# A hybrid state-space and differential-attention layer with a gated feed-forward block

A Trainium2 kernel in raw Bass, and a series of changes to it. Each change is traced through the code, then its result is given.

SP streams the weight matrices, apart from the dt columns of `w_in`, through the four-slot ring `w_raw`. ACT rounds each unit into `w_hi`, DVE writes the remainder into `w_lo`, and PE forms three products per tile into the two PSUM accumulators `acc`. The semaphores `raw_in`, `hi_ready`, `lo_ready` and `mm_done` pass a unit from engine to engine, and `acc_free` returns an accumulator to PE. Attention heads and state-space groups are worked between the units of a chunk through the PSUM tensor `side`, each step with its own counting semaphore. GpSimd computes the reciprocal square roots and adds the state-space mask, and at the end DVE fills the two halves of `out_row`, which SP stores.

## The inputs

The reference program's inputs, by name, type and shape:

~~~text
x: float32 [1, 256, 2048]
mix_norm_w: float32 [1, 2048]
w_in: float32 [1, 2048, 20544]
conv_w: float32 [1, 4, 6144]
conv_b: float32 [1, 6144]
dt_bias: float32 [1, 64]
a_log: float32 [1, 64]
d_skip: float32 [1, 64]
ssm_norm_w: float32 [1, 4096]
w_ssm_proj: float32 [1, 4096, 2048]
q_norm_w: float32 [1, 64]
k_norm_w: float32 [1, 64]
lambda_q1: float32 [1, 64]
lambda_k1: float32 [1, 64]
lambda_q2: float32 [1, 64]
lambda_k2: float32 [1, 64]
subln_w: float32 [1, 128]
w_attn_proj: float32 [1, 2048, 2048]
w_out: float32 [1, 2048, 2048]
ffn_norm_w: float32 [1, 2048]
w_ffn_gate: float32 [1, 2048, 5632]
w_ffn_up: float32 [1, 2048, 5632]
w_ffn_down: float32 [1, 5632, 2048]
~~~

## The kernel

This version passes the check below. Parts that the changes do not touch are left out, as marked.

~~~python
from contextlib import ExitStack, contextmanager
import concourse.bass as bass
import numpy as np
from concourse import mybir
F32 = mybir.dt.float32
F32R = mybir.dt.float32r
BF16 = mybir.dt.bfloat16
ALU = mybir.AluOpType
ACT = mybir.ActivationFunctionType
AX = mybir.AxisListType.X
P = 128
T = 256
TT = T // P
D = 2048
KD = D // P
DI = 2 * D
KI = DI // P
HS = 64
HP = 64
G = 8
HG = HS // G
NS = 128
TAPS = 4
XBC = DI + 2 * G * NS
NA = 16
DH = 64
FF = 5632
KF = FF // P
CW = 512
CT = CW // P
UK = 2
RING = 4
LEAD = 4
UPC = KD // UK
COL_Z = 0
COL_X = DI
COL_BC = COL_X + DI
COL_DT = COL_X + XBC
COL_Q = COL_DT + HS
COL_K = COL_Q + D
COL_V = COL_K + D
COL_GS = COL_V + D
COL_GA = COL_GS + D
NORM_EPS = 1e-6
SUBLN_EPS = 1e-5
LAM_INIT = 0.8 - 0.6 * float(np.exp(-0.3 * 0))
MASKED = -1e30
C_ID, C_TRI, C_MASK_SL, C_MASK_QK, C_ROPE = 0, P, 2 * P, 3 * P, 4 * P
C_ALL = C_ROPE + TT * 2 * DH
R_CONV = 2 * (XBC // P)
R_BIAS, R_MIX, R_FFN, R_SSM, R_SUB = 0, 48, 64, 80, 112
R_ALL = 113
# ... lines 53 to 68 left out
class Tally:
    def __init__(self):
        self.base, self.n = 0, 0
    def step(self, k=1):
        self.n += k
        return self.base + self.n
    def now(self, k=0):
        return self.base + self.n + k
@contextmanager
def repeat(engine, times, counts):
    before = [t.n for t, _ in counts]
    with engine.Fori(0, times) as i:
        for (t, per), n in zip(counts, before):
            t.base, t.n = i * per + n, 0
        yield i
        for t, per in counts:
            assert t.n == per, (t.n, per)
    for (t, per), n in zip(counts, before):
        t.base, t.n = 0, n + times * per
def layer(nc, x, mix_norm_w, w_in, conv_w, conv_b, dt_bias, a_log, d_skip, ssm_norm_w, w_ssm_proj,
# ... lines 89 to 91 left out
    with ctx:
        base = -(-nc.sbuf_base // 64) * 64
        def at(name, kb, shape, dtype=F32):
            return nc.alloc_sbuf_tensor_at(name, shape, dtype, offset=base + int(kb * 1024))
        def sem(name):
            return ctx.enter_context(nc.semaphore(name))
        w_raw = at("w_raw", 0, [P, RING, UK, CW])
        w_hi = at("w_hi", 16, [P, RING, UK, CW], F32R)
        w_lo = at("w_lo", 32, [P, RING, UK, CW], F32R)
        h_hi = at("h_hi", 48, [P, KD, T], F32R)
        h_lo = at("h_lo", 64, [P, KD, T], F32R)
# ... lines 103 to 112 left out
        decay_rate = at("decay_rate", 84, [P, HS])
        d_skip_b = at("d_skip_b", 84.25, [P, HS])
        dt = at("dt", 84.5, [P, TT, HS])
        dA = at("dA", 85, [P, TT, HS])
        neg_acs = at("neg_acs", 85.5, [P, TT, HS])
        small = at("small", 86, [P, 128])
        pool_constants = at("pool_constants", 86.5, [P, 6, 16])
        qk = at("qk", 87, [P, 2, NA, TT, P])
        ya_hi = at("ya_hi", 87, [P, KD, T], F32R)
        ya_lo = at("ya_lo", 103, [P, KD, T], F32R)
        v_all = at("v_all", 119, [P, TT, D])
        bc = at("bc", 135, [P, 2 * G, T])
        merge_a = at("merge_a", 151, [P, KD, T])
        sq = at("sq", 167, [P, TT, CW])
        rot_a = at("rot_a", 171, [P, TT, CW])
        rot_b = at("rot_b", 175, [P, TT, CW])
        rope = at("rope", 179, [P, 2, TT, 2, DH])
        qk_row = at("qk_row", 181, [P, 2, 2, TT, P])
        qkT = at("qkT", 185, [P, 2, T])
# ... lines 132 to 140 left out
        x_row = at("x_row", 119, [P, TT, D])
        rope_in = at("rope_in", 205, [P, TT, 2, DH])
        mask_in = at("mask_in", 206, [P, P])
        yT = at("yT", 87, [P, KI, T])
# ... lines 145 to 173 left out
        acs_dram = nc.dram_tensor("acs_scratch", (HS, T), F32, kind="Internal").ap()
        acc = [ctx.enter_context(nc.psum_tensor(f"acc{p}", [P, 2, CW], F32)) for p in range(2)]
        side = ctx.enter_context(nc.psum_tensor("side", [P, 4, CW], F32))
# ... lines 177 to 221 left out
        def _(sp):
            unit = Tally()
            def load(source, row_tile, col):
                s = unit.n
                if not (unit.n < RING and isinstance(unit.base, int)):
                    sp.wait_ge(lo_ready, unit.now(1 - RING))
                src = source[0, row_tile * P:(row_tile + UK) * P, bass.ds(col, CW)]
                sp.dma_start(w_raw[:, s % RING], src.rearrange("(k p) n -> p k n", p=P)).then_inc(raw_in[s % RING], 16)
                unit.step()
            def chunk(source, col, units=UPC):
                for u in range(units):
                    load(source, u * UK, col)
            for c in range(4):
                chunk(w_in, COL_Q + c * CW)
            for first, pairs in ((COL_K, 2), (COL_V, 2)):
                with repeat(sp, pairs, [(unit, 2 * UPC)]) as i:
                    for c in range(2):
                        chunk(w_in, i * (2 * CW) + first + c * CW)
            sp.wait_ge(qk_ready, 2 * D // CW)
            for n, first in enumerate((COL_BC, COL_GA)):
                with repeat(sp, 2, [(unit, 2 * UPC)]) as i:
                    for c in range(2):
                        for u in range(UPC):
                            if u in (4, 5):
                                a = u - 4
                                head = 8 * n + 2 * c + a
                                sp.wait_ge(qk_T, i * 4 + max(head - 1, 0))
                                src = qk[:, :, bass.ds(i * 4 + head, 1)].rearrange("p w o t d -> p w (o t) d")
                                sp.dma_start(qk_row[:, a], src).then_inc(row_in[a], 16)
                            load(w_in, u * UK, i * (2 * CW) + first + c * CW)
            with repeat(sp, 2, [(unit, 2 * UPC)]) as i:
                for c in range(2):
                    chunk(w_attn_proj, i * (2 * CW) + c * CW)
            sp.wait_ge(pv, NA)
            sp.dma_start(wdt[:], w_in[0, :, COL_DT:COL_DT + HS].rearrange("(k p) n -> p k n", p=P)).then_inc(wdt_in, 16)
            with repeat(sp, G, [(unit, 2 * UPC)]) as i:
                chunk(w_in, i * CW + COL_X)
                chunk(w_in, (i + i) * (CW // 2) + COL_Z)
            with repeat(sp, 2, [(unit, 2 * UPC)]) as i:
                for c in range(2):
                    chunk(w_in, i * (2 * CW) + COL_GS + c * CW)
            sp.wait_ge(y_T, G)
            sp.dma_start(x2[:], x[0].rearrange("(t p) d -> p t d", p=P)).then_inc(x2_in, 16)
            with repeat(sp, 2, [(unit, 4 * UPC)]) as i:
                for c in range(2):
                    chunk(w_ssm_proj, i * (2 * CW) + c * CW, 2 * UPC)
            with repeat(sp, 2, [(unit, 2 * UPC)]) as i:
                for c in range(2):
                    chunk(w_out, i * (2 * CW) + c * CW)
            with repeat(sp, FF // CW, [(unit, 2 * UPC)]) as i:
                chunk(w_ffn_gate, i * CW)
                chunk(w_ffn_up, i * CW)
            out_v = out[0].rearrange("(t p) d -> p t d", p=P)
            def store(c):
                sp.wait_ge(out_ready, c + 1)
                sp.dma_start(out_v[:, :, c * CW:(c + 1) * CW], out_row[:, c % 2]).then_inc(out_done[c % 2], 16)
            for c in range(D // CW):
                for u in range(KF // UK):
                    load(w_ffn_down, u * UK, c * CW)
                    if c and u == KF // UK // 2:
                        store(c - 1)
            store(D // CW - 1)
            for p in range(2):
                sp.wait_ge(out_done[p], 16 * D // CW // 2)
        @block.scalar
        def _(act):
            unit, own = Tally(), Tally()
            nc.scalar.dma_start(cst[:], consts[:, :3 * P]).then_inc(const_in, 16)
            nc.scalar.dma_start(mask_in[:], consts[:, C_MASK_QK:C_MASK_QK + P]).then_inc(const_in, 16)
# ... lines 291 to 294 left out
                nc.scalar.dma_start(rows[0:R_CONV, j], conv_rows[j * R_CONV:(j + 1) * R_CONV, :]).then_inc(rows_in, 16)
            for first, last, vector in ((R_BIAS, R_MIX, conv_b), (R_MIX, R_FFN, mix_norm_w), (R_FFN, R_SSM, ffn_norm_w),
                                        (R_SSM, R_SUB, ssm_norm_w), (R_SUB, R_ALL, subln_w)):
                nc.scalar.dma_start(rows[first:last, 2], vector[0].rearrange("(m p) -> m p", p=P)).then_inc(rows_in, 16)
            for n, vector in enumerate((dt_bias, a_log, d_skip, q_norm_w, k_norm_w, lambda_q1, lambda_k1, lambda_q2, lambda_k2)):
                nc.scalar.dma_start(bcast[:, n], vector[0].partition_broadcast(P)).then_inc(bcast_in, 16)
            nc.scalar.sem_inc(acc_free[0], 1)
            nc.scalar.sem_inc(acc_free[1], 1)
            def link(instruction):
                instruction.then_inc(act_step, 1)
                act.wait_ge(act_step, own.step())
            def split_hi():
                s, r = unit.n, unit.n % RING
                act.wait_ge(raw_in[r], unit.base * (16 // RING) + 16 * (s // RING + 1))
                if not (isinstance(unit.base, int) and s < RING):
                    act.wait_ge(mm_done, unit.now(1 - RING))
                nc.scalar.activation(w_hi[:, r], w_raw[:, r], ACT.Copy).then_inc(hi_ready, 1)
                unit.step()
            def chunk_done():
                act.wait_ge(mm_done, unit.now(-LEAD))
            def sums(p):
                return acc[p][:].rearrange("p b (n t) -> p (b n) t", t=T)
# ... lines 317 to 349 left out
            def conv_first_taps(c, tile, buf):
                chunk_done()
                for n in range(CT):
                    last = nc.scalar.activation(buf[:, n], sums(c)[:, n], ACT.Identity,
                                                bias=cols[:, bass.ds(tile + (R_BIAS + n), 1)],
                                                scale=taps[:, TAPS - 1, bass.ds(tile + n, 1)])
                    if n % 2:
                        last.then_inc(conv_first, 1)
            def qk_transposed(h):
                act.wait_ge(qk_T, h + 1)
                act.wait_ge(scores, h)
                nc.scalar.activation(qkT[:].rearrange("p w t -> p (w t)"), side[:, 0, :], ACT.Copy).then_inc(qkT_ready, 1)
            def head_exps(h, b):
                act.wait_ge(max_ready, h + 1)
                act.wait_ge(wts_ready, h)
                for q in range(TT):
                    cut = slice(0, P) if q == 0 else slice(P, 3 * P)
                    for m in range(2):
                        n = 32 * b + 2 * q + m
                        last = nc.scalar.activation(prob[:, m, cut], side[:, 1 + m, cut], ACT.Exp, bias=att[:, n:n + 1],
                                                    accum_out=att[:, n + 4:n + 5])
                last.then_inc(prob_ready, 1)
            def weights_transposed(h):
                act.wait_ge(wts_T, h + 1)
                act.wait_ge(pv, h)
                nc.scalar.activation(wtsT[:], side[:, 0, 0:3 * P], ACT.Copy).then_inc(wtsT_ready, 1)
            def output_hi(h):
                act.wait_ge(o_T, h + 1)
                nc.scalar.activation(ya_hi[:, bass.ds(h, 1)].rearrange("p o t -> p (o t)"), side[:, 0, 0:T], ACT.Copy,
                                     scale=small[:, 96:97]).then_inc(ya_hi_ready, 1)
            def chunk_with_heads(a):
                for u in range(UPC):
                    split_hi()
                    if u == 0:
                        qk_transposed(a)
                    if u == 1:
                        head_exps(a, 0)
                    if u == 2:
                        qk_transposed(a + 1)
                    if u == 3:
                        weights_transposed(a)
                        head_exps(a + 1, 1)
                    if u == 5:
                        weights_transposed(a + 1)
                    if u >= 6:
                        output_hi(a + (u - 6))
# ... lines 396 to 410 left out
            def tail_squares(g):
                act.wait_ge(y_gated, g + 1)
                for t in range(TT):
                    last = nc.scalar.activation(z_row[:, t], y_row[:, t], ACT.Square, accum_out=small[:, 4 + t:5 + t])
                last.then_inc(y_squared, 1)
            def x_chunk(g, head):
                for u in range(UPC):
                    split_hi()
# ... lines 419 to 490 left out
            def residual_hi(c):
                act.wait_ge(x2_T, c + 1)
                for n in range(CT):
                    k = c * CT + n
                    last = nc.scalar.activation(x2T_hi[:, k], side[:, 2:4].rearrange("p b (n t) -> p (b n) t", t=T)[:, n],
                                                ACT.Copy, scale=cols[:, R_FFN + k:R_FFN + k + 1])
                last.then_inc(x2_hi_ready, 1)
# ... lines 498 to 502 left out
            def gate_silu(i):
                act.wait_ge(gate_f_scaled, i + 1)
                nc.scalar.activation(gate_f[:], gate_f[:], ACT.Silu).then_inc(gate_f_ready, 1)
            def up_hi(i):
                act.wait_ge(a_ready, i + 1)
                nc.scalar.activation(a_hi[:, bass.ds(i * CT, CT)], up_f[:], ACT.Copy).then_inc(a_hi_ready, 1)
            def ffn_pair(i, head):
                for u in range(UPC):
                    split_hi()
# ... lines 512 to 531 left out
        def _(dve):
            unit, own = Tally(), Tally()
            def link(instruction):
                instruction.then_inc(dve_step, 1)
                dve.wait_ge(dve_step, own.step())
            def split_lo():
                r = unit.n % RING
                dve.wait_ge(hi_ready, unit.now(1))
                nc.vector.tensor_tensor(w_lo[:, r], w_raw[:, r], w_hi[:, r].bitcast(F32), ALU.subtract).then_inc(lo_ready, 1)
                unit.step()
            def chunk_done():
                dve.wait_ge(mm_done, unit.now(-LEAD))
            def sums(p):
                return acc[p][:].rearrange("p b (n t) -> p (b n) t", t=T)
# ... lines 546 to 549 left out
            for t in range(TT):
                dve.wait_ge(rstd_ready, t + 1)
                nc.vector.tensor_scalar(x_row[:, t], x_row[:, t], small[:, 2 + t:3 + t], None, ALU.mult).then_inc(x_normed, 1)
            dve.wait_ge(bcast_in, 9 * 16)
            for n in range(2):
# ... lines 555 to 586 left out
            def per_head(tile):
                return tile.rearrange("p t (h d) -> p t h d", d=DH)
            for which in range(2):
                with repeat(dve, 2, [(unit, 2 * UPC), (own, 2)]) as i:
                    for c in range(2):
# ... lines 592 to 594 left out
                        nc.vector.tensor_reduce(out=small[:, 16:32], in_=sq[:].rearrange("p t (h d) -> p (t h) d", d=DH),
                                                op=ALU.add, axis=AX).then_inc(ss_ready, 1)
                        heads, main, swapped = per_head(acc[c][:]), per_head(rot_a[:]), per_head(rot_b[:])
                        shape = [P, TT, CW // DH, DH]
# ... lines 599 to 608 left out
                        for t in range(TT):
                            src = rot_a[:, t].rearrange("p (n s d) -> p n s d", s=2, d=DH)
                            dst = qk[:, which, bass.ds(i * 8 + c * 4, 4), t].rearrange("p n (s d) -> p n s d", d=DH)
                            rstd = small[:, 48 + 8 * t:56 + 8 * t].rearrange("p (n s) -> p n s", s=2).unsqueeze(3)
                            last = nc.vector.tensor_tensor(dst, src, rstd.broadcast_to([P, 4, 2, DH]), ALU.mult)
                        last.then_inc(qk_ready, 1)
            with repeat(dve, 2, [(unit, 2 * UPC)]) as i:
# ... lines 616 to 618 left out
            def conv_other_taps(c, tile, buf, first_seen, done):
                for b in range(2):
                    dve.wait_ge(conv_first, first_seen + (b + 1))
                    for back in range(1, TAPS):
                        for n in (2 * b, 2 * b + 1):
                            last = nc.vector.scalar_tensor_tensor(
                                out=buf[:, n, back:T], in0=sums(c)[:, n, 0:T - back],
                                scalar=taps[:, TAPS - 1 - back, bass.ds(tile + n, 1)], in1=buf[:, n, back:T],
                                op0=ALU.mult, op1=ALU.add)
                        if back < TAPS - 1:
                            link(last)
                last.then_inc(conv_done, 1)
                dve.wait_ge(conv_done, done)
                nc.vector.sem_inc(acc_free[c], 1)
            def row_maxes(h, b):
                dve.wait_ge(scores, h + 1)
                n = 32 * b
                nc.vector.tensor_reduce(out=att[:, n:n + 2], in_=side[:, 1:3, 0:P], op=ALU.max, axis=AX, negate=True)
                nc.vector.tensor_reduce(out=att[:, n + 2:n + 4], in_=side[:, 1:3, P:3 * P], op=ALU.max, axis=AX,
                                        negate=True).then_inc(max_ready, 1)
            def weights(h, b):
                dve.wait_ge(prob_ready, h + 1)
                dve.wait_ge(wts_T, h)
                n = 32 * b
                link(nc.vector.reciprocal(att[:, n + 8:n + 12], att[:, n + 4:n + 8]))
                total = att[:, n + 4:n + 8].rearrange("p (q m) -> p q m", m=2)
                inverse = att[:, n + 8:n + 12].rearrange("p (q m) -> p q m", m=2)
                link(nc.vector.scalar_tensor_tensor(out=att[:, n + 12:n + 14], in0=inverse[:, :, 1], scalar=small[:, 80:81],
                                                    in1=total[:, :, 0], op0=ALU.mult, op1=ALU.mult))
                for q in range(TT):
                    cut = slice(0, P) if q == 0 else slice(P, 3 * P)
                    last = nc.vector.scalar_tensor_tensor(out=wts[:, cut], in0=prob[:, 1, cut], scalar=att[:, n + 12 + q:n + 13 + q],
                                                          in1=prob[:, 0, cut], op0=ALU.mult, op1=ALU.add)
                last.then_inc(wts_ready, 1)
            def head_output(h, b):
                dve.wait_ge(pv, h + 1)
                dve.wait_ge(o_T, h)
                n = 32 * b
                for q in range(TT):
                    last = nc.vector.tensor_scalar(o_row[:, q], side[:, 3, q * P:(q + 1) * P], att[:, n + 8 + 2 * q:n + 9 + 2 * q],
                                                   None, ALU.mult)
                link(last)
                for q in range(TT):
                    last = nc.vector.tensor_tensor_reduce(out=o_sq[:, q], in0=o_row[:, q], in1=o_row[:, q], scale=1.0, scalar=0.0,
                                                          op0=ALU.mult, op1=ALU.add, accum_out=att[:, n + 14 + q:n + 15 + q])
                last.then_inc(o_sums, 1)
            def head_normed(h, b):
                dve.wait_ge(o_rstd, h + 1)
                for q in range(TT):
                    n = 32 * b + 18 + q
                    last = nc.vector.tensor_scalar(o_row[:, q], o_row[:, q], att[:, n:n + 1], None, ALU.mult)
                last.then_inc(o_ready, 1)
            def output_lo(h):
                dve.wait_ge(ya_hi_ready, h + 1)
                nc.vector.scalar_tensor_tensor(
                    out=ya_lo[:, bass.ds(h, 1)].rearrange("p o t -> p (o t)"), in0=side[:, 0, 0:T], scalar=small[:, 96:97],
                    in1=ya_hi[:, bass.ds(h, 1)].rearrange("p o t -> p (o t)").bitcast(F32),
                    op0=ALU.mult, op1=ALU.subtract).then_inc(ya_lo_ready, 1)
            def chunk_with_heads(a):
                for u in range(UPC):
                    split_lo()
                    if u == 1:
                        row_maxes(a, 0)
                    if u == 2:
                        weights(a, 0)
                    if u == 3:
                        row_maxes(a + 1, 1)
                    if u == 4:
                        weights(a + 1, 1)
                        head_output(a, 0)
                    if u == 5:
                        head_normed(a, 0)
                    if u == 6:
                        head_output(a + 1, 1)
                        output_lo(a)
                        head_normed(a + 1, 1)
                    if u == 7:
                        output_lo(a + 1)
# ... lines 697 to 712 left out
            def tail_gated(g):
                dve.wait_ge(y_sum, g + 1)
                dve.wait_ge(skip_ready, g + 1)
                nc.vector.tensor_tensor(y_row[:], side[:, 0:2], y_row[:], ALU.add).then_inc(y_added, 1)
                dve.wait_ge(y_added, g + 1)
                dve.wait_ge(z_ready, g + 1)
                nc.vector.tensor_tensor(y_row[:], y_row[:], z_row[:], ALU.mult).then_inc(y_gated, 1)
            def tail_normed(g):
                dve.wait_ge(y_rstd, g + 1)
                for t in range(TT):
                    last = nc.vector.tensor_scalar(y_row[:, t], y_row[:, t], small[:, 8 + t:9 + t], None, ALU.mult)
                last.then_inc(y_ready, 1)
            def tail_transposed(g):
                dve.wait_ge(y_T, g + 1)
                nc.vector.tensor_tensor(yT[:, bass.ds(g * CT, CT)], side[:, 2:4].rearrange("p b (n t) -> p (b n) t", t=T),
                                        cols[:, bass.ds(g * CT + R_SSM, CT)].unsqueeze(2).broadcast_to([P, CT, T]),
                                        ALU.mult).then_inc(yT_ready, 1)
            def steps_of_dt():
# ... lines 731 to 748 left out
                nc.vector.scalar_tensor_tensor(out=dA[:], in0=dt[:], scalar=-1.0,
                                               in1=decay_rate[:].unsqueeze(1).broadcast_to([P, TT, HS]),
                                               op0=ALU.mult, op1=ALU.mult).then_inc(dA_ready, 1)
            def x_chunk(g, head):
                for u in range(UPC):
                    split_lo()
# ... lines 755 to 768 left out
            def decays(g, hf):
                dve.wait_ge(decay_exp, g * 2 + (hf + 1))
                if hf == 0:
                    dve.wait_ge(cb_ready, g + 1)
                heads = decay[:, hf * 4:hf * 4 + 4]
                nc.vector.tensor_tensor(heads, heads, cb[:].unsqueeze(1).broadcast_to([P, 4, 3 * P]), ALU.mult).then_inc(decay_ready, 1)
# ... lines 775 to 808 left out
            with repeat(dve, 2, [(unit, 4 * UPC), (own, 2)]) as i:
                for c in range(2):
# ... lines 811 to 815 left out
                    nc.vector.sem_inc(acc_free[c], 1)
                    nc.vector.tensor_tensor(m_row[:], m_row[:], merge_a[:, cut], ALU.add).then_inc(m_ready, 1)
                    dve.wait_ge(m_hi_ready, i * 2 + (c + 1))
                    nc.vector.tensor_tensor(m_lo[:, cut], m_row[:], m_hi[:, cut].bitcast(F32), ALU.subtract).then_inc(m_lo_ready, 1)
            def residual_lo(c):
                dve.wait_ge(x2_hi_ready, c + 1)
                for n in range(CT):
                    k = c * CT + n
                    last = nc.vector.scalar_tensor_tensor(
                        out=x2T_lo[:, k], in0=side[:, 2:4].rearrange("p b (n t) -> p (b n) t", t=T)[:, n],
                        scalar=cols[:, R_FFN + k:R_FFN + k + 1], in1=x2T_hi[:, k].bitcast(F32), op0=ALU.mult, op1=ALU.subtract)
                last.then_inc(x2_lo_ready, 1)
            dve.wait_ge(x2_in, 16)
            for c in range(D // CW):
# ... lines 830 to 834 left out
                cut = slice(c * CW, (c + 1) * CW)
                nc.vector.tensor_tensor(x2[:, :, cut], acc[c % 2][:], x2[:, :, cut], ALU.add).then_inc(x2_ready, 1)
                dve.wait_ge(x2_ready, c + 1)
                nc.vector.sem_inc(acc_free[c % 2], 1)
            def ffn_pair(i, head):
                for u in range(UPC):
                    split_lo()
# ... lines 842 to 858 left out
                link(nc.vector.tensor_tensor(up_f[:], sums(1), rstd, ALU.mult))
                nc.vector.sem_inc(acc_free[1], 1)
                dve.wait_ge(gate_f_ready, i + 1)
                nc.vector.tensor_tensor(up_f[:], up_f[:], gate_f[:], ALU.mult).then_inc(a_ready, 1)
# ... lines 863 to 865 left out
            ffn_pair(0, True)
            with repeat(dve, FF // CW - 1, [(unit, 2 * UPC), (own, 1)]) as i:
                ffn_pair(i + 1, False)
            for c in range(D // CW):
                final = c == D // CW - 1
                for u in range(KF // UK - (LEAD if final else 0)):
                    split_lo()
                dve.wait_ge(mm_done, unit.now(0 if final else -LEAD))
                if c >= 2:
                    dve.wait_ge(out_done[c % 2], 16)
                cut = slice(c * CW, (c + 1) * CW)
                nc.vector.tensor_tensor(out_row[:, c % 2], acc[c % 2][:], x2[:, :, cut], ALU.add).then_inc(out_ready, 1)
                dve.wait_ge(out_ready, c + 1)
                nc.vector.sem_inc(acc_free[c % 2], 1)
        @block.gpsimd
        def _(pool):
            own = Tally()
            def rsqrt(out, mean_of, sums_at, tmp, eps):
                n = sums_at.shape[1]
                nc.gpsimd.tensor_tensor(tmp, sums_at, constant[1 / mean_of][:, 0:n], ALU.mult).then_inc(pool_step, 1)
                pool.wait_ge(pool_step, own.step())
                nc.gpsimd.tensor_tensor(tmp, tmp, constant[eps][:, 0:n], ALU.add).then_inc(pool_step, 1)
                pool.wait_ge(pool_step, own.step())
                return nc.gpsimd.tensor_tensor(out, tmp, small[:, 64:64 + sums_at.shape[1]], ALU.pow)
            constant = {}
            for n, value in enumerate((1 / D, 1 / DH, 1 / (2 * DH), 1 / CW, NORM_EPS, SUBLN_EPS)):
                constant[value] = pool_constants[:, n]
                nc.gpsimd.memset(constant[value], value)
            nc.gpsimd.memset(small[:, 64:80], -0.5).then_inc(pool_step, 1)
            pool.wait_ge(pool_step, own.step())
            for t in range(TT):
                pool.wait_ge(ss_ready, t + 1)
                rsqrt(small[:, 2 + t:3 + t], D, small[:, t:t + 1], small[:, 92 + t:93 + t], NORM_EPS).then_inc(rstd_ready, 1)
            with repeat(pool, 2 * D // CW, [(own, 2)]) as i:
                pool.wait_ge(ss_ready, i + (TT + 1))
                rsqrt(small[:, 48:64], DH, small[:, 16:32], small[:, 32:48], NORM_EPS).then_inc(rstd_ready, 1)
            with repeat(pool, NA // 2, [(own, 4)]) as i:
                for b in range(2):
                    pool.wait_ge(o_sums, i * 2 + (b + 1))
                    n = 32 * b
                    rsqrt(att[:, n + 18:n + 20], 2 * DH, att[:, n + 14:n + 16], att[:, n + 16:n + 18], SUBLN_EPS).then_inc(o_rstd, 1)
            def tail(g):
                pool.wait_ge(y_squared, g + 1)
                rsqrt(small[:, 8:10], CW, small[:, 4:6], small[:, 6:8], SUBLN_EPS).then_inc(y_rstd, 1)
            def loads(g):
                for hf in range(2):
                    heads = acs_dram[bass.ds(g * HG + hf * 4, 4), :]
                    pool.dma_start(acs_b[:, hf], heads.partition_broadcast(P)).then_inc(acs_in[hf], 16)
            def group(g):
                mask = mask_sl.unsqueeze(1).broadcast_to([P, 4, P])
                for hf in range(2):
                    pool.wait_ge(acs_in[hf], g * 16 + 16)
                    nc.gpsimd.tensor_tensor(acs_m[:, hf], acs_b[:, hf, :, P:T], mask, ALU.add).then_inc(acs_masked, 1)
                    nc.gpsimd.tensor_tensor(acs_b[:, hf, :, 0:P], acs_b[:, hf, :, 0:P], mask, ALU.add).then_inc(acs_masked, 1)
                by_head = "p (h d) -> p h d"
                pool.wait_ge(xrow_ready, g + 1)
                for t in range(TT):
                    x_heads = y_row[:, t].rearrange(by_head, d=HP)
                    last = nc.gpsimd.tensor_tensor(
                        x_heads, x_heads, d_skip_b[:, bass.ds(g * HG, HG)].unsqueeze(2).broadcast_to([P, HG, HP]), ALU.mult)
                last.then_inc(skip_ready, 1)
            pool.wait_ge(acs_ready, 2)
            pool.dma_start(acs_dram[:], acsT[:]).then_inc(acs_out, 16)
            pool.wait_ge(acs_out, 16)
            loads(0)
            group(0)
            with repeat(pool, G - 1, [(own, 2)]) as i:
                pool.wait_ge(decay_exp, i * 2 + 2)
                loads(i + 1)
                tail(i)
                group(i + 1)
            tail(G - 1)
            pool.wait_ge(x2_ss, 1)
            rsqrt(small[:, 88:90], D, small[:, 86:88], small[:, 90:92], NORM_EPS).then_inc(x2_rstd, 1)
        @block.tensor
        def _(pe):
            unit, pair = Tally(), Tally()
            def rows_unit(p, k0, stat_hi, stat_lo, first, last):
                r = unit.n % RING
                pe.wait_ge(lo_ready, unit.step())
                for kk in range(UK):
                    for t in range(TT):
                        cut = slice(t * P, (t + 1) * P)
                        for n, (a, w) in enumerate(((stat_hi, w_hi), (stat_hi, w_lo), (stat_lo, w_hi))):
                            done = nc.tensor.matmul(acc[p][:, t], a[:, k0 + kk, cut], w[:, r, kk], start=first and kk == n == 0,
                                                    stop=last and kk == UK - 1 and n == 2)
                done.then_inc(mm_done, 1)
            def cols_unit(p, k0, mov_hi, mov_lo, first, last):
                r = unit.n % RING
                pe.wait_ge(lo_ready, unit.step())
                for kk in range(UK):
                    for c in range(CT):
# ... lines 958 to 962 left out
                done.then_inc(mm_done, 1)
            def chunk(kind, p, hi, lo, units=UPC, between=None):
                pe.wait_ge(acc_free[p], pair.now(1))
                for u in range(units):
                    kind(p, u * UK, hi, lo, u == 0, u == units - 1)
                    if between is not None:
                        between(u)
                if p:
                    pair.step()
            def transpose(out_at, in_):
                return nc.tensor.transpose(out_at, in_, ident)
# ... lines 974 to 991 left out
            with repeat(pe, 6, [(unit, 2 * UPC), (pair, 1)]) as i:
                for c in range(2):
                    chunk(rows_unit, c, h_hi, h_lo)
            def head_rows(h, b):
                for w in range(2):
                    for t in range(TT):
                        n = w * TT + t
                        last = transpose(side[:, 0, n * P:(n + 1) * P], qk_row[:, b, w, t])
                last.then_inc(qk_T, 1)
            def head_scores(h):
                pe.wait_ge(qkT_ready, h + 1)
                pe.wait_ge(prob_ready, h)
                for m in range(2):
                    half = slice(m * DH, (m + 1) * DH)
                    for q in range(TT):
                        first, width = q * P, (q + 1) * P
                        nc.tensor.matmul(side[:, 1 + m, first:first + width], qkT[half, 0, q * P:(q + 1) * P],
                                         qkT[half, 1, 0:width], start=True, stop=False)
                        last = nc.tensor.matmul(side[:, 1 + m, first + width - P:first + width], ident_b[:], mask_b[:],
                                                start=False, stop=True)
                last.then_inc(scores, 1)
            def head_weights(h):
                pe.wait_ge(wts_ready, h + 1)
                for n in range(3):
                    last = transpose(side[:, 0, n * P:(n + 1) * P], wts[:, n * P:(n + 1) * P])
                last.then_inc(wts_T, 1)
            def head_values(h):
                pe.wait_ge(wtsT_ready, h + 1)
                pe.wait_ge(o_sums, h)
                v0, v1 = (v_all[:, t, bass.ds(h * P, P)] for t in range(TT))
                nc.tensor.matmul(side[:, 3, 0:P], wtsT[:, 0:P], v0, start=True, stop=True)
                nc.tensor.matmul(side[:, 3, P:2 * P], wtsT[:, P:2 * P], v0, start=True, stop=False)
                nc.tensor.matmul(side[:, 3, P:2 * P], wtsT[:, 2 * P:3 * P], v1, start=False, stop=True).then_inc(pv, 1)
            def head_out(h):
                pe.wait_ge(o_ready, h + 1)
                for t in range(TT):
                    last = transpose(side[:, 0, t * P:(t + 1) * P], o_row[:, t])
                last.then_inc(o_T, 1)
            def heads_between(a):
                def between(u):
                    if u == 0:
                        pe.wait_ge(row_in[0], a * 8 + 16)
                        pe.wait_ge(ya_lo_ready, a)
                        head_rows(a, 0)
                    if u == 1:
                        head_scores(a)
                    if u == 2:
                        pe.wait_ge(row_in[1], a * 8 + 16)
                        head_rows(a + 1, 1)
                    if u == 3:
                        pe.wait_ge(qkT_ready, a + 2)
                        head_weights(a)
                        head_scores(a + 1)
                    if u == 4:
                        head_values(a)
                    if u == 5:
                        head_weights(a + 1)
                    if u == 6:
                        head_values(a + 1)
                        head_out(a)
                    if u == 7:
                        pe.wait_ge(ya_lo_ready, a + 1)
                        head_out(a + 1)
                return between
            for n in range(2):
                with repeat(pe, 2, [(unit, 2 * UPC), (pair, 1)]) as i:
                    for c in range(2):
                        chunk(cols_unit, c, h_hi, h_lo, between=heads_between(i * 4 + (8 * n + 2 * c)))
            def last_heads(u):
                if u == UPC - 2:
                    pe.wait_ge(ya_lo_ready, NA)
            pe.wait_ge(ya_lo_ready, NA - UK)
            with repeat(pe, 2, [(unit, 2 * UPC), (pair, 1)]) as i:
                for c in range(2):
                    chunk(cols_unit, c, ya_hi, ya_lo, between=last_heads)
            def dt_products():
                pe.wait_ge(wdt_ready, 1)
                for t in range(TT):
                    cut = slice(t * P, (t + 1) * P)
                    for k in range(KD):
                        for n, (a, w) in enumerate(((h_hi, wdt_hi), (h_hi, wdt_lo), (h_lo, wdt_hi))):
                            last = nc.tensor.matmul(side[:, 0, t * HS:(t + 1) * HS], a[:, k, cut], w[:, k],
                                                    start=k == n == 0, stop=k == KD - 1 and n == 2)
                last.then_inc(dt_sum, 1)
            def cumulative():
                pe.wait_ge(dA_ready, 1)
                nc.tensor.matmul(side[:, 1, 0:HS], tri, dA[:, 0], start=True, stop=True)
                nc.tensor.matmul(side[:, 1, HS:2 * HS], ones[:], dA[:, 0], start=True, stop=False)
                nc.tensor.matmul(side[:, 1, HS:2 * HS], tri, dA[:, 1], start=False, stop=True)
                nc.tensor.matmul(side[0:HS, 2, 0:P], dA[:, 0], tri, start=True, stop=True)
                nc.tensor.matmul(side[0:HS, 2, P:T], dA[:, 0], ones[:], start=True, stop=False)
                nc.tensor.matmul(side[0:HS, 2, P:T], dA[:, 1], tri, start=False, stop=True).then_inc(acs_sum, 1)
# ... lines 1084 to 1095 left out
            def to_columns(tile, first):
                for n in range(CT):
                    for t in range(TT):
                        at_col = (n % 2) * T + t * P
                        last = transpose(side[:, 2 + n // 2, at_col:at_col + P], tile[:, t, first + n * P:first + (n + 1) * P])
                return last
            def tail_between(g):
                def between(u):
                    if u in (0, 1):
                        y_products(g, u)
                    if u == 6:
                        pe.wait_ge(y_ready, g + 1)
                        pe.wait_ge(xrow_ready, g + 1)
                        to_columns(y_row, 0).then_inc(y_T, 1)
                return between
            def first_between(u):
                if u == 2:
                    dt_products()
                if u == 6:
                    cumulative()
            def z_between(g, first=False):
                def between(u):
                    if u == 0:
                        pe.wait_ge(bT_ready, g + 1)
                        if first:
                            pe.wait_ge(acs_ready, 2)
                        else:
                            pe.wait_ge(y_added, g)
                        c_rows = bc[:, bass.ds(g + G, 1)].rearrange("p o t -> p (o t)")
                        c_late = bc[:, bass.ds(g + G, 1), P:T].rearrange("p o t -> p (o t)")
                        nc.tensor.matmul(side[:, 0, 0:T], bT[:, 0:P], c_rows, start=True, stop=True)
                        nc.tensor.matmul(side[:, 0, T:T + P], bT[:, P:T], c_late, start=True, stop=True).then_inc(cb_sum, 1)
                    if u == 2:
                        pe.wait_ge(xs_ready, g + 1)
                        if not first:
                            pe.wait_ge(yT_ready, g)
                        for n in range(CT):
                            for t in range(TT):
                                last = transpose(side[:, 2 + t, n * P:(n + 1) * P], conv_x[:, n, t * P:(t + 1) * P])
                        last.then_inc(xs_T, 1)
# ... lines 1136 to 1147 left out
            def residual_columns(c):
                pe.wait_ge(x2_ready, c + 1)
                if c:
                    pe.wait_ge(x2_lo_ready, c)
                else:
                    pe.wait_ge(yT_ready, G)
                to_columns(x2, c * CW).then_inc(x2_T, 1)
            def out_between(c):
                def between(u):
                    if c == 0 and u == UPC - 3:
                        pe.wait_ge(m_lo_ready, 4)
                    if c and u == 3:
                        residual_columns(c - 1)
                return between
# ... lines 1162 to 1180 left out
            def last_ffn(u):
                if u == KF // UK - 3:
                    pe.wait_ge(a_lo_ready, FF // CW)
# ... lines 1184 to 1187 left out
def kernel(**inputs):
# ... lines 1189 to 1196 left out
    aps = [nc.dram_tensor(n, a.shape, F32, kind="ExternalInput").ap() for n, a in arrays.items()]
    out = nc.dram_tensor("out", (1, T, D), F32, kind="ExternalOutput").ap()
# ... lines 1199 to 1202 left out
~~~

## The check

Each version is built for the chip and then run in the instruction-level simulator with its race detector on. The run must end, and the outputs must be finite and agree with the reference within bounds. A version can fail by a data race (a PSUM bank conflict among them), a semaphore race, a deadlock, NaN or inf, wrong values, a read of memory that it has not written, or a refusal by the build. The simulator fills memory that was never written with NaN and refuses most reads of bytes that still belong to an earlier tile.

## Change 1, to the kernel above

~~~diff
--- before.py
+++ after.py
@@ -271,16 +271,13 @@
             with repeat(sp, FF // CW, [(unit, 2 * UPC)]) as i:
                 chunk(w_ffn_gate, i * CW)
                 chunk(w_ffn_up, i * CW)
+            with repeat(sp, 2, [(unit, KF)]) as i:
+                for c in range(2):
+                    chunk(w_ffn_down, i * (2 * CW) + c * CW, KF // UK)
             out_v = out[0].rearrange("(t p) d -> p t d", p=P)
-            def store(c):
+            for c in range(D // CW):
                 sp.wait_ge(out_ready, c + 1)
                 sp.dma_start(out_v[:, :, c * CW:(c + 1) * CW], out_row[:, c % 2]).then_inc(out_done[c % 2], 16)
-            for c in range(D // CW):
-                for u in range(KF // UK):
-                    load(w_ffn_down, u * UK, c * CW)
-                    if c and u == KF // UK // 2:
-                        store(c - 1)
-            store(D // CW - 1)
             for p in range(2):
                 sp.wait_ge(out_done[p], 16 * D // CW // 2)
         @block.scalar
~~~

The w_ffn_down loads on SP move into a two-pass repeat of KF units each, and the four stores of out_row, the first three previously issued midway through the next chunk's loads, now follow all the loads. Two things are to be checked: whether SP can reach each store before DVE's wait on out_done stops the lo_ready counts its loads need, and whether KF units per pass keep the RING slots aligned.

`load` for the down unit with zero-based index s waits until `lo_ready` counts s - 3 down units beyond the 624 earlier ones. The repeat issues 2 × 44 = 88 such loads, and all four stores stand behind them. DVE's down loop makes 22, 22, 22 and 18 calls of `split_lo`. Those 84 are the last of the 88, because four were made earlier under `LEAD`.

When chunk 2 reaches `dve.wait_ge(out_done[c % 2], 16)`, 4 + 66 = 70 down units are split. SP can therefore issue indices 0 to 73, and index 74 needs a count of 71. DVE makes that split only in chunk 3, behind its wait on `out_done[0]`. `out_done[0]` first rises with the store of chunk 0, and SP has it behind index 74. SP waits for DVE and DVE for SP. ACT then lacks the raw unit, and PE lacks the 71st `lo_ready`.

For the slots, 624 and 44 are multiples of `RING`, and two chunks of 22 satisfy the assertion in `repeat`, so they stay aligned. The circle through `out_done` and `lo_ready` never opens.

Verdict: it deadlocks.

Result: the version deadlocked.

~~~text
DeadlockException: Deadlock detected!
simulate(): machine quiescent with 30 timeline(s) still parked — deadlock:
  core 0 I-13095: parked on DeviceAcquire { device: Engine { engine: PE, component: WAIT_STAGE }, role: OTHER, parts: DeviceParts { mask: 65535, mode: 0 } }
  core 0 I-13095: parked on SemWait { wait: SyncWait { sync_type: semaphore, id: 105, ant_name: Some("lo_ready"), wait_mode: sem_ge_reg, wait_value: None, wait_reg: Some("PE_tmp_13092") }, receive_overhead_ns: 29 }
  core 0 I-13096: parked on DeviceAcquire { device: Engine { engine: PE, component: WAIT_STAGE }, role: OTHER, parts: DeviceParts { mask: 65535, mode: 0 } }
  core 0 I-13097: parked on DeviceAcquire { device: Engine { engine: PE, component: WAIT_STAGE }, role: OTHER, parts: DeviceParts { mask: 65535, mode: 0 } }
[cut]
~~~

## Change 2, to the kernel above

~~~diff
--- before.py
+++ after.py
@@ -116,7 +116,7 @@
         dA = at("dA", 85, [P, TT, HS])
         neg_acs = at("neg_acs", 85.5, [P, TT, HS])
         small = at("small", 86, [P, 128])
-        pool_constants = at("pool_constants", 86.5, [P, 6, 16])
+        inverses = at("inverses", 86.5, [P, 4, 16])
         qk = at("qk", 87, [P, 2, NA, TT, P])
         ya_hi = at("ya_hi", 87, [P, KD, T], F32R)
         ya_lo = at("ya_lo", 103, [P, KD, T], F32R)
@@ -882,15 +882,15 @@
             own = Tally()
             def rsqrt(out, mean_of, sums_at, tmp, eps):
                 n = sums_at.shape[1]
-                nc.gpsimd.tensor_tensor(tmp, sums_at, constant[1 / mean_of][:, 0:n], ALU.mult).then_inc(pool_step, 1)
+                nc.gpsimd.tensor_tensor(tmp, sums_at, inverse[mean_of][:, 0:n], ALU.mult).then_inc(pool_step, 1)
                 pool.wait_ge(pool_step, own.step())
-                nc.gpsimd.tensor_tensor(tmp, tmp, constant[eps][:, 0:n], ALU.add).then_inc(pool_step, 1)
+                nc.gpsimd.tensor_scalar(tmp, tmp, eps, None, ALU.add).then_inc(pool_step, 1)
                 pool.wait_ge(pool_step, own.step())
                 return nc.gpsimd.tensor_tensor(out, tmp, small[:, 64:64 + sums_at.shape[1]], ALU.pow)
-            constant = {}
-            for n, value in enumerate((1 / D, 1 / DH, 1 / (2 * DH), 1 / CW, NORM_EPS, SUBLN_EPS)):
-                constant[value] = pool_constants[:, n]
-                nc.gpsimd.memset(constant[value], value)
+            inverse = {}
+            for n, width in enumerate((D, DH, 2 * DH, CW)):
+                inverse[width] = inverses[:, n]
+                nc.gpsimd.memset(inverse[width], 1.0 / width)
             nc.gpsimd.memset(small[:, 64:80], -0.5).then_inc(pool_step, 1)
             pool.wait_ge(pool_step, own.step())
             for t in range(TT):
~~~

In rsqrt on GpSimd, the epsilon add becomes a tensor_scalar with an immediate, and pool_constants, with six rows, is replaced by inverses, with four rows looked up by width. Two things are to be checked: whether each rsqrt still makes the two pool_step increments that own and the repeat counts assume, and whether inverse[mean_of] names a row written with the right reciprocal before its first read.

`rsqrt` issues a multiply and an epsilon add, each with `.then_inc(pool_step, 1)` and each followed by `pool.wait_ge(pool_step, own.step())`. The `tensor_scalar` carries the increment that the second `tensor_tensor` carried, so a call still makes two steps. The repeats hold one, two and one calls against 2, 4 and 2 in their `own` counts, and each wait names exactly the increments issued before it. The closing `ALU.pow` reads `tmp` only after the second wait.

The calls pass `D`, `DH`, `2 * DH` and `CW`, that is 2048, 64, 128 and 512: four distinct keys, each set to `1.0 / width` in its own row of 16. The largest `n` is 16, from `small[:, 16:32]`. The rows take 256 bytes at 86.5, below `qk` at 87.

Their memsets precede that of `small[:, 64:80]`, whose increment is waited for. The Trainium skill's "GPSIMD Engine Reference" says each core serves its own 16 partitions of every instruction and moves on when its share is finished, so every row is written before any read.

Verdict: it passes the check.

Result: the version passed the check.

## Change 3, to the kernel above

~~~diff
--- before.py
+++ after.py
@@ -116,7 +116,6 @@
         dA = at("dA", 85, [P, TT, HS])
         neg_acs = at("neg_acs", 85.5, [P, TT, HS])
         small = at("small", 86, [P, 128])
-        pool_constants = at("pool_constants", 86.5, [P, 6, 16])
         qk = at("qk", 87, [P, 2, NA, TT, P])
         ya_hi = at("ya_hi", 87, [P, KD, T], F32R)
         ya_lo = at("ya_lo", 103, [P, KD, T], F32R)
@@ -256,7 +255,7 @@
             sp.dma_start(wdt[:], w_in[0, :, COL_DT:COL_DT + HS].rearrange("(k p) n -> p k n", p=P)).then_inc(wdt_in, 16)
             with repeat(sp, G, [(unit, 2 * UPC)]) as i:
                 chunk(w_in, i * CW + COL_X)
-                chunk(w_in, (i + i) * (CW // 2) + COL_Z)
+                chunk(w_in, i * CW + COL_Z)
             with repeat(sp, 2, [(unit, 2 * UPC)]) as i:
                 for c in range(2):
                     chunk(w_in, i * (2 * CW) + COL_GS + c * CW)
@@ -881,25 +880,18 @@
         def _(pool):
             own = Tally()
             def rsqrt(out, mean_of, sums_at, tmp, eps):
-                n = sums_at.shape[1]
-                nc.gpsimd.tensor_tensor(tmp, sums_at, constant[1 / mean_of][:, 0:n], ALU.mult).then_inc(pool_step, 1)
-                pool.wait_ge(pool_step, own.step())
-                nc.gpsimd.tensor_tensor(tmp, tmp, constant[eps][:, 0:n], ALU.add).then_inc(pool_step, 1)
+                nc.gpsimd.tensor_scalar(tmp, sums_at, 1.0 / mean_of, eps, ALU.mult, ALU.add).then_inc(pool_step, 1)
                 pool.wait_ge(pool_step, own.step())
                 return nc.gpsimd.tensor_tensor(out, tmp, small[:, 64:64 + sums_at.shape[1]], ALU.pow)
-            constant = {}
-            for n, value in enumerate((1 / D, 1 / DH, 1 / (2 * DH), 1 / CW, NORM_EPS, SUBLN_EPS)):
-                constant[value] = pool_constants[:, n]
-                nc.gpsimd.memset(constant[value], value)
             nc.gpsimd.memset(small[:, 64:80], -0.5).then_inc(pool_step, 1)
             pool.wait_ge(pool_step, own.step())
             for t in range(TT):
                 pool.wait_ge(ss_ready, t + 1)
                 rsqrt(small[:, 2 + t:3 + t], D, small[:, t:t + 1], small[:, 92 + t:93 + t], NORM_EPS).then_inc(rstd_ready, 1)
-            with repeat(pool, 2 * D // CW, [(own, 2)]) as i:
+            with repeat(pool, 2 * D // CW, [(own, 1)]) as i:
                 pool.wait_ge(ss_ready, i + (TT + 1))
                 rsqrt(small[:, 48:64], DH, small[:, 16:32], small[:, 32:48], NORM_EPS).then_inc(rstd_ready, 1)
-            with repeat(pool, NA // 2, [(own, 4)]) as i:
+            with repeat(pool, NA // 2, [(own, 2)]) as i:
                 for b in range(2):
                     pool.wait_ge(o_sums, i * 2 + (b + 1))
                     n = 32 * b
@@ -929,7 +921,7 @@
             pool.wait_ge(acs_out, 16)
             loads(0)
             group(0)
-            with repeat(pool, G - 1, [(own, 2)]) as i:
+            with repeat(pool, G - 1, [(own, 1)]) as i:
                 pool.wait_ge(decay_exp, i * 2 + 2)
                 loads(i + 1)
                 tail(i)
~~~

The multiply and the add in rsqrt become one two-operation tensor_scalar with immediates, pool_constants is removed, the own counts of three GpSimd loops are halved, and the COL_Z column is written as i * CW. Two things are to be checked: whether every pool_step wait matches the increments made by then, and whether i * CW + COL_Z builds and names the same columns as before.

`rsqrt` now issues one `tensor_scalar` with `.then_inc(pool_step, 1)` and one `own.step()` before `ALU.pow` reads `tmp`. The memset of `small[:, 64:80]` makes step 1 and the two calls in the `TT` loop make steps 2 and 3. The three repeats hold one, two and one calls, against `(own, 1)`, `(own, 2)` and `(own, 1)`, so the assertion in `repeat` holds and `t.base` advances by the real increments. They add 8, 16 and 7 steps; the last `tail` and the final call bring the total to 36. Each wait names its own instruction's count. The factor and epsilon are immediates, so nothing needs the removed rows.

`(i + i) * (CW // 2)` is 2i × 256, which equals `i * CW`. `COL_Z` is 0, so eight passes take columns 0 to 4095, ending where `COL_X` = 4096 begins. The form is that of `i * CW + COL_X` one line above, and adding zero already occurs in `i * (2 * CW) + c * CW` at c = 0. The same columns reach `w_raw`.

Verdict: it passes the check.

Result: the version passed the check.

## Change 4, on top of change 2

~~~diff
--- before.py
+++ after.py
@@ -271,16 +271,13 @@
             with repeat(sp, FF // CW, [(unit, 2 * UPC)]) as i:
                 chunk(w_ffn_gate, i * CW)
                 chunk(w_ffn_up, i * CW)
+            with repeat(sp, 2, [(unit, KF)]) as i:
+                for c in range(2):
+                    chunk(w_ffn_down, i * (2 * CW) + c * CW, KF // UK)
             out_v = out[0].rearrange("(t p) d -> p t d", p=P)
-            def store(c):
+            for c in range(D // CW):
                 sp.wait_ge(out_ready, c + 1)
                 sp.dma_start(out_v[:, :, c * CW:(c + 1) * CW], out_row[:, c % 2]).then_inc(out_done[c % 2], 16)
-            for c in range(D // CW):
-                for u in range(KF // UK):
-                    load(w_ffn_down, u * UK, c * CW)
-                    if c and u == KF // UK // 2:
-                        store(c - 1)
-            store(D // CW - 1)
             for p in range(2):
                 sp.wait_ge(out_done[p], 16 * D // CW // 2)
         @block.scalar
~~~

SP now loads w_ffn_down in a two-pass repeat of two chunks each, and issues the four stores from out_row in a separate loop after it. Two things are to be checked: whether a repeat of KF units matches the Tally and keeps raw_in slots in step with ACT, and whether the stores that raise out_done can be issued while DVE waits on out_done for chunks two and three.

SP enters the repeat after 624 units, and each pass makes two chunks of `KF // UK` = 22 loads, so 44 meets the assertion. Both 624 and 44 divide by `RING`, so a unit keeps its slot. Each slot has received 156 increments of 16 by then, which is 624 × 4, as ACT's `split_hi` counts them, by `unit.base * (16 // RING)` or by `16 * (s // RING)`. The slots stay in step.

The stores stand behind all 88 loads. On DVE, chunks 0 to 2 make 66 splits after the four made ahead under `LEAD`, so 70 down units are split when chunk 2 meets `dve.wait_ge(out_done[c % 2], 16)`. The last 18 splits follow that wait.

SP's 75th down load waits through `unit.now(1 - RING)` for the 71st split. DVE makes it in chunk 3, after `out_done[0]` reaches 16. That increment belongs to the store of chunk 0, which SP reaches only after its 88th load. SP is held on `lo_ready`, DVE on `out_done[0]`, ACT on `raw_in` for the 75th unit and PE on the 71st `lo_ready`, so the kernel stops.

Verdict: it deadlocks.

Result: the version deadlocked.

~~~text
DeadlockException: Deadlock detected!
simulate(): machine quiescent with 30 timeline(s) still parked — deadlock:
  core 0 I-13093: parked on DeviceAcquire { device: Engine { engine: PE, component: WAIT_STAGE }, role: OTHER, parts: DeviceParts { mask: 65535, mode: 0 } }
  core 0 I-13093: parked on SemWait { wait: SyncWait { sync_type: semaphore, id: 105, ant_name: Some("lo_ready"), wait_mode: sem_ge_reg, wait_value: None, wait_reg: Some("PE_tmp_13090") }, receive_overhead_ns: 29 }
  core 0 I-13094: parked on DeviceAcquire { device: Engine { engine: PE, component: WAIT_STAGE }, role: OTHER, parts: DeviceParts { mask: 65535, mode: 0 } }
  core 0 I-13095: parked on DeviceAcquire { device: Engine { engine: PE, component: WAIT_STAGE }, role: OTHER, parts: DeviceParts { mask: 65535, mode: 0 } }
[cut]
~~~

## Change 5, to the kernel above

~~~diff
--- before.py
+++ after.py
@@ -256,7 +256,7 @@
             sp.dma_start(wdt[:], w_in[0, :, COL_DT:COL_DT + HS].rearrange("(k p) n -> p k n", p=P)).then_inc(wdt_in, 16)
             with repeat(sp, G, [(unit, 2 * UPC)]) as i:
                 chunk(w_in, i * CW + COL_X)
-                chunk(w_in, (i + i) * (CW // 2) + COL_Z)
+                chunk(w_in, i * CW + COL_Z)
             with repeat(sp, 2, [(unit, 2 * UPC)]) as i:
                 for c in range(2):
                     chunk(w_in, i * (2 * CW) + COL_GS + c * CW)
@@ -271,16 +271,13 @@
             with repeat(sp, FF // CW, [(unit, 2 * UPC)]) as i:
                 chunk(w_ffn_gate, i * CW)
                 chunk(w_ffn_up, i * CW)
+            with repeat(sp, 2, [(unit, KF)]) as i:
+                for c in range(2):
+                    chunk(w_ffn_down, i * (2 * CW) + c * CW, KF // UK)
             out_v = out[0].rearrange("(t p) d -> p t d", p=P)
-            def store(c):
+            for c in range(D // CW):
                 sp.wait_ge(out_ready, c + 1)
                 sp.dma_start(out_v[:, :, c * CW:(c + 1) * CW], out_row[:, c % 2]).then_inc(out_done[c % 2], 16)
-            for c in range(D // CW):
-                for u in range(KF // UK):
-                    load(w_ffn_down, u * UK, c * CW)
-                    if c and u == KF // UK // 2:
-                        store(c - 1)
-            store(D // CW - 1)
             for p in range(2):
                 sp.wait_ge(out_done[p], 16 * D // CW // 2)
         @block.scalar
~~~

The COL_Z column expression becomes i * CW + COL_Z, and SP's w_ffn_down loads go into a repeat with all stores of out_row placed after it. Two things are to be checked: whether the new column expression builds and selects the same columns of w_in, and whether SP's remaining loads can finish without lo_ready increments that DVE makes only after its wait on out_done.

`(i + i) * (CW // 2)` is 2i × 256 = 512i, and `i * CW` is the same number. `COL_Z` is 0, so the eight passes read columns 0 to 4095 of `w_in`, up to `COL_X`. The expression has the form of `i * CW + COL_X` on the line above. It builds and selects the same columns.

`load` holds each down unit until the unit four places earlier has raised `lo_ready`. The two passes of 44 loads all come before the first `sp.wait_ge(out_ready, c + 1)`. DVE's down loop calls `split_lo` 22, 22, 22 and 18 times, on top of four splits made ahead under `LEAD`.

In chunk 2 DVE has split 70 down units and then waits for `out_done[0]` at 16. SP can issue 74 down loads on that; the 75th needs split 71, which DVE issues in chunk 3. `out_done[0]` first rises with the store of chunk 0, and SP has 14 loads left in front of it. Each engine waits on a count that the other raises later in its own program, so neither moves again.

Verdict: it deadlocks.

Result: the version deadlocked.

~~~text
DeadlockException: Deadlock detected!
simulate(): machine quiescent with 30 timeline(s) still parked — deadlock:
  core 0 I-13091: parked on DeviceAcquire { device: Engine { engine: PE, component: WAIT_STAGE }, role: OTHER, parts: DeviceParts { mask: 65535, mode: 0 } }
  core 0 I-13091: parked on SemWait { wait: SyncWait { sync_type: semaphore, id: 105, ant_name: Some("lo_ready"), wait_mode: sem_ge_reg, wait_value: None, wait_reg: Some("PE_tmp_13088") }, receive_overhead_ns: 29 }
  core 0 I-13092: parked on DeviceAcquire { device: Engine { engine: PE, component: WAIT_STAGE }, role: OTHER, parts: DeviceParts { mask: 65535, mode: 0 } }
  core 0 I-13093: parked on DeviceAcquire { device: Engine { engine: PE, component: WAIT_STAGE }, role: OTHER, parts: DeviceParts { mask: 65535, mode: 0 } }
[cut]
~~~

## Change 6, to the kernel above

~~~diff
--- before.py
+++ after.py
@@ -22,6 +22,7 @@
 NS = 128
 TAPS = 4
 XBC = DI + 2 * G * NS
+STARTED = 1
 NA = 16
 DH = 64
 FF = 5632
@@ -298,6 +299,8 @@
                 nc.scalar.dma_start(rows[first:last, 2], vector[0].rearrange("(m p) -> m p", p=P)).then_inc(rows_in, 16)
             for n, vector in enumerate((dt_bias, a_log, d_skip, q_norm_w, k_norm_w, lambda_q1, lambda_k1, lambda_q2, lambda_k2)):
                 nc.scalar.dma_start(bcast[:, n], vector[0].partition_broadcast(P)).then_inc(bcast_in, 16)
+            for stage in (qk_T, scores, prob_ready, wts_ready, wts_T, pv, o_sums, o_T, ya_lo_ready):
+                nc.scalar.sem_inc(stage, STARTED)
             nc.scalar.sem_inc(acc_free[0], 1)
             nc.scalar.sem_inc(acc_free[1], 1)
             def link(instruction):
@@ -356,12 +359,12 @@
                     if n % 2:
                         last.then_inc(conv_first, 1)
             def qk_transposed(h):
-                act.wait_ge(qk_T, h + 1)
-                act.wait_ge(scores, h)
+                act.wait_ge(qk_T, h + 1 + STARTED)
+                act.wait_ge(scores, h + STARTED)
                 nc.scalar.activation(qkT[:].rearrange("p w t -> p (w t)"), side[:, 0, :], ACT.Copy).then_inc(qkT_ready, 1)
             def head_exps(h, b):
                 act.wait_ge(max_ready, h + 1)
-                act.wait_ge(wts_ready, h)
+                act.wait_ge(wts_ready, h + STARTED)
                 for q in range(TT):
                     cut = slice(0, P) if q == 0 else slice(P, 3 * P)
                     for m in range(2):
@@ -370,11 +373,11 @@
                                                     accum_out=att[:, n + 4:n + 5])
                 last.then_inc(prob_ready, 1)
             def weights_transposed(h):
-                act.wait_ge(wts_T, h + 1)
-                act.wait_ge(pv, h)
+                act.wait_ge(wts_T, h + 1 + STARTED)
+                act.wait_ge(pv, h + STARTED)
                 nc.scalar.activation(wtsT[:], side[:, 0, 0:3 * P], ACT.Copy).then_inc(wtsT_ready, 1)
             def output_hi(h):
-                act.wait_ge(o_T, h + 1)
+                act.wait_ge(o_T, h + 1 + STARTED)
                 nc.scalar.activation(ya_hi[:, bass.ds(h, 1)].rearrange("p o t -> p (o t)"), side[:, 0, 0:T], ACT.Copy,
                                      scale=small[:, 96:97]).then_inc(ya_hi_ready, 1)
             def chunk_with_heads(a):
@@ -631,14 +634,14 @@
                 dve.wait_ge(conv_done, done)
                 nc.vector.sem_inc(acc_free[c], 1)
             def row_maxes(h, b):
-                dve.wait_ge(scores, h + 1)
+                dve.wait_ge(scores, h + 1 + STARTED)
                 n = 32 * b
                 nc.vector.tensor_reduce(out=att[:, n:n + 2], in_=side[:, 1:3, 0:P], op=ALU.max, axis=AX, negate=True)
                 nc.vector.tensor_reduce(out=att[:, n + 2:n + 4], in_=side[:, 1:3, P:3 * P], op=ALU.max, axis=AX,
                                         negate=True).then_inc(max_ready, 1)
             def weights(h, b):
-                dve.wait_ge(prob_ready, h + 1)
-                dve.wait_ge(wts_T, h)
+                dve.wait_ge(prob_ready, h + 1 + STARTED)
+                dve.wait_ge(wts_T, h + STARTED)
                 n = 32 * b
                 link(nc.vector.reciprocal(att[:, n + 8:n + 12], att[:, n + 4:n + 8]))
                 total = att[:, n + 4:n + 8].rearrange("p (q m) -> p q m", m=2)
@@ -651,8 +654,8 @@
                                                           in1=prob[:, 0, cut], op0=ALU.mult, op1=ALU.add)
                 last.then_inc(wts_ready, 1)
             def head_output(h, b):
-                dve.wait_ge(pv, h + 1)
-                dve.wait_ge(o_T, h)
+                dve.wait_ge(pv, h + 1 + STARTED)
+                dve.wait_ge(o_T, h + STARTED)
                 n = 32 * b
                 for q in range(TT):
                     last = nc.vector.tensor_scalar(o_row[:, q], side[:, 3, q * P:(q + 1) * P], att[:, n + 8 + 2 * q:n + 9 + 2 * q],
@@ -901,7 +904,7 @@
                 rsqrt(small[:, 48:64], DH, small[:, 16:32], small[:, 32:48], NORM_EPS).then_inc(rstd_ready, 1)
             with repeat(pool, NA // 2, [(own, 4)]) as i:
                 for b in range(2):
-                    pool.wait_ge(o_sums, i * 2 + (b + 1))
+                    pool.wait_ge(o_sums, i * 2 + (b + 1) + STARTED)
                     n = 32 * b
                     rsqrt(att[:, n + 18:n + 20], 2 * DH, att[:, n + 14:n + 16], att[:, n + 16:n + 18], SUBLN_EPS).then_inc(o_rstd, 1)
             def tail(g):
@@ -1000,7 +1003,7 @@
                 last.then_inc(qk_T, 1)
             def head_scores(h):
                 pe.wait_ge(qkT_ready, h + 1)
-                pe.wait_ge(prob_ready, h)
+                pe.wait_ge(prob_ready, h + STARTED)
                 for m in range(2):
                     half = slice(m * DH, (m + 1) * DH)
                     for q in range(TT):
@@ -1011,13 +1014,13 @@
                                                 start=False, stop=True)
                 last.then_inc(scores, 1)
             def head_weights(h):
-                pe.wait_ge(wts_ready, h + 1)
+                pe.wait_ge(wts_ready, h + 1 + STARTED)
                 for n in range(3):
                     last = transpose(side[:, 0, n * P:(n + 1) * P], wts[:, n * P:(n + 1) * P])
                 last.then_inc(wts_T, 1)
             def head_values(h):
                 pe.wait_ge(wtsT_ready, h + 1)
-                pe.wait_ge(o_sums, h)
+                pe.wait_ge(o_sums, h + STARTED)
                 v0, v1 = (v_all[:, t, bass.ds(h * P, P)] for t in range(TT))
                 nc.tensor.matmul(side[:, 3, 0:P], wtsT[:, 0:P], v0, start=True, stop=True)
                 nc.tensor.matmul(side[:, 3, P:2 * P], wtsT[:, P:2 * P], v0, start=True, stop=False)
@@ -1031,7 +1034,7 @@
                 def between(u):
                     if u == 0:
                         pe.wait_ge(row_in[0], a * 8 + 16)
-                        pe.wait_ge(ya_lo_ready, a)
+                        pe.wait_ge(ya_lo_ready, a + STARTED)
                         head_rows(a, 0)
                     if u == 1:
                         head_scores(a)
~~~

ACT raises nine attention semaphores by STARTED at the beginning, and many of the waits on them on ACT, DVE, GpSimd and PE add STARTED to their thresholds. Two things are to be checked: whether SP's waits on qk_T and pv still hold its DMAs until PE has read qk_row and v_all, and whether PE's later waits on ya_lo_ready still cover every output_lo they guard.

SP's waits on `qk_T` and `pv` are met one count early. SP copies head 2j to `qk_row[:, 0]` in chunk j after loading unit 3. That load needs the split of unit 7 in chunk j - 1, whose `split_hi` needs `mm_done` for unit 3. `head_rows(2j - 2)` precedes that unit on PE, and the Trainium skill's "TensorE: Matmul & The Clock Gate" has matmuls complete in program order. Slot 1's chain ends at unit 4, behind `head_rows(2j - 1)`. The `pv` wait follows 32 projection loads; the last needs 24 projection units multiplied, after every `head_values`.

At u == 7, PE's wait no longer covers `output_lo(a)`, but `head_out(a + 1)` waits for `head_normed(a + 1, 1)`, later in DVE's strict FIFO. The `NA - UK` wait admits 13 heads, but a = 14 already required 14 through `a + STARTED`. The `NA` wait admits 15. In a projection chunk only unit 7 reads tiles 14 and 15, and DVE splits even the first of these after `output_lo(15)`, since its splits lead by only `LEAD` = 4 units.

Verdict: it passes the check.

Result: the version passed the check.
